# A change to a kernel

A Trainium2 kernel in Tile for eight cores. Each change is traced through the code before it is run; then its result is given, and at the end why.

## The inputs

From the reference program:

~~~python
D_MODEL = 1024
BATCH = 1
SEQ = 1024
DEPTH = 1
CHUNK = 64
SGU_BLOCK = 128
SGU_WIDTH = D_MODEL
SGU_GROUPS = 8
SGU_GROUP_DIM = SGU_WIDTH // SGU_GROUPS
RWKV_HEAD = 64
RWKV_WIDTH = D_MODEL
RWKV_HEADS = RWKV_WIDTH // RWKV_HEAD
DECAY_LORA = max(32, int(round(1.8 * D_MODEL ** 0.5 / 32)) * 32)
ICLR_LORA = max(32, int(round(1.8 * D_MODEL ** 0.5 / 32)) * 32)
GATE_LORA = max(32, int(round(0.6 * D_MODEL ** 0.8 / 32)) * 32)
D_FF = int(round(8 * D_MODEL / 3 / 128)) * 128
CONV_WIDTH = 3
LN_EPS = 1e-5
GN_EPS = 64e-5
ALPHA = (2.0 * DEPTH) ** 0.25
BETA = (8.0 * DEPTH) ** -0.25
SHIFT_W = 3 * RWKV_WIDTH + DECAY_LORA + ICLR_LORA + GATE_LORA
IN_COLS = 2 * SGU_WIDTH + SHIFT_W + 2 * D_MODEL
IN_SPLITS = [SGU_WIDTH, 2 * SGU_WIDTH, 2 * SGU_WIDTH + SHIFT_W]
RWKV_SPLITS = [RWKV_WIDTH, 2 * RWKV_WIDTH, 3 * RWKV_WIDTH, 3 * RWKV_WIDTH + DECAY_LORA,
               3 * RWKV_WIDTH + DECAY_LORA + ICLR_LORA]
_first_inputs = setup_float32
~~~

The reference program's inputs, by name, type and shape, before any split over the cores:

~~~text
x: bfloat16 [1, 1024, 1024]
ln_in_g: bfloat16 [1024]
ln_in_b: bfloat16 [1024]
w_in: bfloat16 [1, 1024, 7456]
b_gate: bfloat16 [1, 2048]
mu_shift: bfloat16 [1, 3360]
sgu_ln_g: bfloat16 [1, 1024]
sgu_ln_b: bfloat16 [1, 1024]
w_s: bfloat16 [1, 8, 128, 128]
b_s: bfloat16 [1, 8, 128]
w0: bfloat16 [1, 1024]
w2: bfloat16 [1, 64, 1024]
a0: bfloat16 [1, 1024]
a2: bfloat16 [1, 64, 1024]
g2: bfloat16 [1, 160, 1024]
k_k: bfloat16 [1, 1024]
k_a: bfloat16 [1, 1024]
r_k: bfloat16 [1, 16, 64]
lnx_g: bfloat16 [1, 1024]
lnx_b: bfloat16 [1, 1024]
w_o: bfloat16 [1, 1024, 1024]
ln1_g: bfloat16 [1, 1024]
ln1_b: bfloat16 [1, 1024]
w_up: bfloat16 [1, 1024, 5376]
conv_w: bfloat16 [1, 3, 2688]
conv_b: bfloat16 [1, 2688]
w_down: bfloat16 [1, 2688, 1024]
ln2_g: bfloat16 [1, 1024]
ln2_b: bfloat16 [1, 1024]
~~~

## The kernel

This version passes the check below.

~~~python
import numpy as np
import ml_dtypes
from concourse import mybir
import concourse.bass as bass
from concourse.libnrt import PhysicalAddress
from concourse.replica_groups import get_dma_mask_from_physical, logical_to_physical_core_id
F32 = mybir.dt.float32
BF = mybir.dt.bfloat16
AF = mybir.ActivationFunctionType
ALU = mybir.AluOpType
ALPHA = 2.0 ** 0.25
LN_EPS = 1e-5
GN_EPS = 64e-5
CDEC = 0.6065306597126334
ALL8 = ("core_a", "core_b", "hbm")
NF = 21
DFF = 2688
def input_shard_spec():
    s = {k: (None, ALL8) for k in ("sgu_ln_g", "sgu_ln_b", "w0", "a0", "k_k", "k_a", "lnx_g", "lnx_b")}
    s.update({k: (None, None, ALL8) for k in ("w2", "a2", "g2")})
    s["w_s"] = (None, ALL8, None, None)
    s["b_s"] = (None, ALL8, None)
    s["r_k"] = (None, ALL8, None)
    s["x"] = (None, ALL8, None)
    return s
def _tables():
    i = np.arange(128)
    p, t = i[:, None], i[None, :]
    same = (p // 64) == (t // 64)
    s64, t64 = p % 64, np.arange(64)[None, :]
    cols = [
        s64 < t64, s64 <= t64,
        s64 == t64,
        same,
        (s64 == t64) - 1.0 / 64,
    ]
    for l in range(6):
        cols.append((s64 == t64) | (((s64 >> (l + 1)) == (t64 >> (l + 1))) & (((s64 >> l) & 1) == 0) & (((t64 >> l) & 1) == 1)))
    cols.append((s64 == t64) | (((s64 >> 1) == (t64 >> 1)) & ((s64 & 1) == 1) & ((t64 & 1) == 0)))
    cols = [np.broadcast_to(np.asarray(c, dtype=np.float32), (128, c.shape[1])) for c in cols]
    return np.ascontiguousarray(np.concatenate(cols, 1)).astype(ml_dtypes.bfloat16)
def kernel(tc, ins, outs):
    nc = tc.nc
    out = outs[0]
    V, A, G, P, S = nc.vector, nc.scalar, nc.gpsimd, nc.tensor, nc.sync
    groups = [list(range(8))]
    def load(o, i):
        return S.dma_start(out=o, in_=i if isinstance(i, bass.AP) else i[tuple(slice(None) for _ in i.shape)])
    import contextlib
    import itertools
    es = contextlib.ExitStack()
    with es:
        es.enter_context(tc.manual_schedule(engines={mybir.EngineType.Pool, mybir.EngineType.SP}))
        cst = es.enter_context(tc.sbuf_pool(name="cst", bufs=1))
        pj = es.enter_context(tc.psum_pool(name="pj", bufs=2))
        pr = es.enter_context(tc.psum_pool(name="pr", bufs=4))
        pz = es.enter_context(tc.psum_pool(name="pz", bufs=2))
        late = es.enter_context(tc.sbuf_pool(name="late", bufs=1))
        ph1 = contextlib.ExitStack()
        wts = ph1.enter_context(tc.sbuf_pool(name="wts", bufs=1))
        per = ph1.enter_context(tc.sbuf_pool(name="per", bufs=1))
        tmp = ph1.enter_context(tc.sbuf_pool(name="tmp", bufs=2))
        def PJ(dt=F32, shape=(128, 512)):
            return pj.tile(list(shape), dt, name="pjt", tag="pj")
        def PR(dt=F32, shape=(128, 512)):
            return pr.tile(list(shape), dt, name="prt", tag="pr")
        def PZ(shape=(128, 64)):
            return pz.tile(list(shape), F32, name="pzt", tag="pz")
        x2 = ins["x"][0]
        pA = cst.tile([128, 128], BF, name="pA")
        pB = cst.tile([128, 128], BF, name="pB")
        pC = cst.tile([128, 128], BF, name="pC")
        pD = cst.tile([128, 128], BF, name="pD")
        for t in (pA, pD, pC, pB):
            V.memset(t[:], 0.0)
        ident = cst.tile([128, 128], BF, name="ident")
        G.memset(ident[:], 0.0)
        G.affine_select(out=ident[:], in_=ident[:], pattern=[[1, 128]], compare_op=ALU.not_equal, fill=1.0, base=0, channel_multiplier=-1)
        cmask = cst.tile([128, 512], BF, name="cmask")
        G.memset(cmask[:], 1.0)
        G.memset(cmask[:].rearrange("p (n t) -> p n t", t=64)[:, :, 0:1], 0.0)
        nhalf = cst.tile([128, 16], F32, name="nhalf")
        G.memset(nhalf[:], -0.5)
        ones1 = cst.tile([128, 128], BF, name="ones1")
        G.memset(ones1[:], 1.0)
        wi = ins["w_in"][0].rearrange("(k p) c -> p k c", p=128)
        wp = {}
        wA = late.tile([128, 8, 768], BF, name="wA")
        wAf = wA[:].rearrange("p k c -> p (k c)")
        def part(o, n):
            return wAf[:, o:o + 8 * n].rearrange("p (k c) -> p k c", k=8)
        wpl = {"k": part(2304, 128), "r": part(3328, 128), "v": part(4352, 128)}
        def load_w(nm, base):
            t = wpl[nm] if nm in wpl else wts.tile([128, 8, 128], BF, name="w_" + nm)
            load(t[:], wi[:, :, bass.ds(pid_s * 128 + base, 128)])
            wp[nm] = t
        xo = tmp.tile([128, 1024], BF, name="xo", tag="big", bufs=12)
        for q in range(2):
            A.dma_start(out=xo[:, q * 512:(q + 1) * 512], in_=x2[:, q * 512:(q + 1) * 512])
        A.dma_start(out=pD[0:8, :], in_=ins["ln_in_g"].rearrange("(a b) -> a b", a=8))
        A.dma_start(out=pD[8:16, :], in_=ins["ln_in_b"].rearrange("(a b) -> a b", a=8))
        wlora = part(0, 288)
        LOFF = 2048 + 3072
        load(wlora[:], wi[:, :, LOFF:LOFF + 288])
        load(pA[3:5, :], ins["mu_shift"][0, 3072:3328].rearrange("(s c) -> s c", s=2))
        load(pA[5:6, 0:32], ins["mu_shift"][:, 3328:3360])
        pid_s = S.partition_id()
        load(pA[0:3, :], ins["mu_shift"][0, 0:3072].rearrange("(s c) -> s c", s=3)[:, bass.ds(pid_s * 128, 128)])
        A.dma_start(out=pA[6:7, :], in_=ins["a0"][:, :])
        A.dma_start(out=pA[7:8, :], in_=ins["k_k"][:, :])
        A.dma_start(out=pA[8:9, :], in_=ins["k_a"][:, :])
        A.dma_start(out=pA[9:10, :], in_=ins["w0"][:, :])
        load_w("k", 2048 + 1024)
        load_w("r", 2048)
        def gate_write(ap, dep):
            A.activation(ap, dep, AF.Copy)
        pcol = cst.tile([128, 64], F32, name="pcol")
        pcd = cst.tile([128, 16], F32, name="pcd")
        pcb = cst.tile([128, 84], F32, name="pcb")
        dv = cst.tile([128, 16], F32, name="dv")
        C = lambda i: pcol[:, i:i + 1]
        D = lambda i: dv[:, i:i + 1]
        def cols(dst, src, lo, hi):
            ps = PR(BF, (128, 128))
            P.transpose(ps[:], src[:], ident[:])
            V.tensor_copy(dst[:, lo:hi], ps[:, lo:hi])
            return ps
        def ln_piece(st, src, q, w=256):
            for i in range(q, q + (2 if w == 512 else 1)):
                V.bn_stats(st[:, i, :], src[:, i * 256:(i + 1) * 256])
        def ln_done(st, n, pool, pfx):
            mv_ = pool.tile([128, 2], F32, name=pfx + "mv")
            V.bn_aggr(mv_[:], st[:].rearrange("p a b -> p (a b)"))
            rs = pool.tile([128, 1], F32, name=pfx + "rs")
            V.tensor_scalar_add(rs[:], mv_[:, 1:2], LN_EPS)
            G.tensor_tensor(rs[:], rs[:], nhalf[:, 0:1], op=ALU.pow)
            return mv_, rs
        def ln_stats(src, pool, pfx):
            st = pool.tile([128, 2, 6], F32, name=pfx + "st")
            for q in range(2):
                V.bn_stats(st[:, q, :], src[:, q * 512:(q + 1) * 512])
            return ln_done(st, 2, pool, pfx)
        xg = [per.tile([128, 9, 4, 128], BF, name="xg%d" % q) for q in range(2)]
        for q in range(2):
            G.memset(xg[q][:, 0, :, 127:128], 0.0)
        lg0 = per.tile([128, 8, 128], BF, name="lg0")
        lg1 = per.tile([128, 8, 256], BF, name="lg1")
        rst = per.tile([128, 8, 48], F32, name="rst")
        mk = cst.tile([128, 8, 128], BF, name="mk")
        cc = ph1.enter_context(tc.collective(replica_groups=groups, shared_outs=[xg[0][:, 1:9], xg[1][:, 1:9], lg0[:], lg1[:], rst[:], mk[:]], sems=6))
        xs = [tmp.tile([128, 4, 128], BF, name="xs%d" % q, tag="s", bufs=13) for q in range(2)]
        xn = per.tile([128, 1024], BF, name="xn")
        cols(pcd, pD, 0, 16)
        mvo, rso = ln_stats(xo[:], per, "lo")
        for q in range(2):
            V.tensor_scalar(xn[:, q * 512:(q + 1) * 512], xo[:, q * 512:(q + 1) * 512], mvo[:, 0:1], rso[:], op0=ALU.subtract, op1=ALU.mult)
            ps = [PR(BF, (128, 256)) for _ in range(2)]
            for k4 in range(4):
                k = q * 4 + k4
                P.transpose(ps[k4 % 2][:, k4 // 2 * 128:(k4 // 2 + 1) * 128], xn[:, k * 128:(k + 1) * 128], ident[:])
            for k4 in range(4):
                k = q * 4 + k4
                src = ps[k4 % 2][:, k4 // 2 * 128:(k4 // 2 + 1) * 128]
                if k % 2 == 0:
                    A.activation(xs[q][:, k4, :], src, AF.Identity, scale=pcd[:, k:k + 1], bias=pcd[:, 8 + k:9 + k])
                else:
                    V.tensor_scalar(xs[q][:, k4, :], src, pcd[:, k:k + 1], pcd[:, 8 + k:9 + k], op0=ALU.mult, op1=ALU.add)
        incs = [cc.remote_dma_broadcast_einops(xg[q][:, 1:9].rearrange("p r k t -> p r (k t)"), xs[q][:].rearrange("p k t -> p (k t)"), remote_sem=cc.sems[q], repeat="R p f -> S p R f") for q in range(2)]
        for q in range(2):
            cc.wait_inc(cc.sems[q], incs[q], acquire=[xg[q][:, 1:9]])
        gate_write(wpl["v"][:, 0, 0:1], xs[1][:, 3, 0:1])
        load_w("v", 2048 + 2048)
        tab = cst.tile([128, 832], BF, name="tab")
        load(tab[:], nc.inline_tensor(_tables(), name="tabs"))
        w2p = cst.tile([128, 128], BF, name="w2p")
        a2p = cst.tile([128, 128], BF, name="a2p")
        V.memset(w2p[64:128, :], 0.0)
        V.memset(a2p[0:64, :], 0.0)
        load(w2p[0:64, :], ins["w2"][0])
        load(a2p[64:128, :], ins["a2"][0])
        g2a = cst.tile([128, 128], BF, name="g2a")
        g2b = cst.tile([32, 128], BF, name="g2b")
        load(g2a[:], ins["g2"][0, 0:128, :])
        load(g2b[:], ins["g2"][0, 128:160, :])
        load(pC[9:10, :], ins["r_k"].rearrange("a h c -> a (h c)"))
        load(pC[10:11, :], ins["lnx_g"])
        load(pC[11:12, :], ins["lnx_b"])
        load(pC[12:14, :], ins["b_gate"][0].rearrange("(s c) -> s c", s=2)[:, bass.ds(pid_s * 128, 128)])
        load(pC[14:15, :], ins["sgu_ln_g"])
        load(pC[33:41, :], ins["ln1_g"].rearrange("o (a b) -> (o a) b", a=8))
        load(pC[41:49, :], ins["ln1_b"].rearrange("o (a b) -> (o a) b", a=8))
        wsr = cst.tile([128, 128], BF, name="wsr")
        load(wsr[:], ins["w_s"][0, 0])
        sgb = cst.tile([128, 128], BF, name="sgb")
        load(sgb[:], ins["sgu_ln_b"][:, :].broadcast_to([128, 128]))
        bsr = cst.tile([1, 128], BF, name="bsr")
        load(bsr[:], ins["b_s"][0])
        load(pB[0:63, :], ins["conv_w"][0].rearrange("w (a b) -> (w a) b", b=128))
        load(pB[63:84, :], ins["conv_b"].rearrange("o (a b) -> (o a) b", b=128))
        def load_bc(dst, nm):
            src = ins[nm].rearrange("(o c) -> o c", o=1) if len(ins[nm].shape) == 1 else ins[nm][:, :]
            load(dst, src.broadcast_to([128, 1024]))
        wo = late.tile([128, 8, 1024], BF, name="wo")
        wur = ins["w_up"][0].rearrange("(k p) c -> p k c", p=128)
        wdr = ins["w_down"][0].rearrange("(f p) c -> p f c", p=128)
        wor = ins["w_o"][0].rearrange("(k p) c -> p k c", p=128)
        wupt = {}
        FCH = 3
        def load_up(pool, c, hv, dep=None):
            t = pool.tile([128, 8, FCH * 128], BF, name="wup%d_%d" % (c, hv))
            if dep is not None:
                G.tensor_copy(t[:, :, 0:1], dep)
            o = hv * DFF + c * FCH * 128
            for q in range(2):
                load(t[:, q * 4:(q + 1) * 4, :], wur[:, q * 4:(q + 1) * 4, o:o + FCH * 128])
            for j in range(FCH):
                wupt[(hv, c * FCH + j)] = (t, j)
        def load_up4():
            for hv in (1, 0):
                o = hv * DFF + 4 * FCH * 128
                t = wA[:, :, hv * 384:(hv + 1) * 384]
                for q in range(2):
                    load(t[:, q * 4:(q + 1) * 4, :], wur[:, q * 4:(q + 1) * 4, o:o + FCH * 128])
                for j in range(FCH):
                    wupt[(hv, 4 * FCH + j)] = (t, j)
        def late_w(dep):
            t = wts.tile([128, 8, 128], BF, name="w_sv")
            G.tensor_copy(t[:, :, 0:1], dep)
            load(t[:], wi[:, :, bass.ds(pid_s * 128 + 1024, 128)])
            wp["sv"] = t
            load_w("gb", 2048 + 3360 + 1024)
            load_w("u", 0)
            load_w("ga", 2048 + 3360)
        def prefetch():
            for q in range(4):
                load(wo[:, q * 2:(q + 1) * 2, :], wor[:, q * 2:(q + 1) * 2, :])
            for c in range(4):
                load_up(late, c, 1)
                load_up(late, c, 0)
            load_up4()
        msk = tab[:, 0:128].rearrange("p (e t) -> p e t", e=2)
        id64 = tab[:, 128:192]
        bone = tab[:, 192:320]
        cmat = tab[:, 320:384]
        moff = tab[:, 384:768].rearrange("p (l t) -> p l t", l=6)
        moff0t = tab[:, 768:832]
        def cols_A():
            ps = cols(pcol, pA, 0, 9)
            V.tensor_scalar(dv[:, 12:13], ps[:, 9:10], 0.5, None, op0=ALU.mult)
            V.tensor_scalar(dv[:, 0:6], pcol[:, 0:6], -1.0, 1.0, op0=ALU.mult, op1=ALU.add)
            V.tensor_scalar(dv[:, 6:7], C(6), 0.5, None, op0=ALU.mult)
            V.tensor_scalar(dv[:, 7:8], C(8), 0.5, None, op0=ALU.mult)
            V.tensor_scalar(dv[:, 8:9], C(8), -0.5, 1.0, op0=ALU.mult, op1=ALU.add)
        def cols_C():
            cols(pcol, pC, 9, 49)
            V.tensor_scalar(dv[:, 9:11], pcol[:, 12:14], 0.5, None, op0=ALU.mult)
            V.tensor_scalar(dv[:, 11:12], C(14), 0.5, None, op0=ALU.mult)
            cols(pcb, pB, 0, 84)
        T5 = 512
        NS = 13
        def proj(w, hf, m=128):
            ps = PJ()
            for k in range(8):
                P.matmul(ps[0:m, :], lhsT=w(k), rhs=xg[k // 4][:, 1 + hf * 4:5 + hf * 4, k % 4, :], start=k == 0, stop=k == 7)
            return ps
        def proj_g(w, hf):
            ps = PJ()
            for k in range(8):
                P.matmul(ps[:], lhsT=w(k), rhs=xg[k // 4][:, 1 + hf * 4:5 + hf * 4, k % 4, :], start=k == 0, stop=k == 7)
                if k % 2 and k < 7:
                    yield
            return ps
        last = {}
        def shift_mix(nm, w, i, hf, m=128):
            ps = proj(w, hf, m)
            o = tmp.tile([128, T5], BF, name="mx_" + nm)
            A.activation(o[0:m, :], ps[0:m, :], AF.Identity, scale=dv[0:m, i:i + 1])
            V.scalar_tensor_tensor(o[0:m, 1:T5], ps[0:m, 0:T5 - 1], pcol[0:m, i:i + 1], o[0:m, 1:T5], op0=ALU.mult, op1=ALU.add)
            if hf == 0:
                lt = per.tile([128, 1], F32, name="lt_" + nm)
                V.tensor_scalar(lt[0:m, :], ps[0:m, T5 - 1:T5], pcol[0:m, i:i + 1], None, op0=ALU.mult)
                last[nm] = lt
            else:
                V.tensor_tensor(o[0:m, 0:1], o[0:m, 0:1], last[nm][0:m, :], op=ALU.add)
            return o
        def c3(t):
            return t.rearrange("p (n t) -> p n t", t=64)
        def blk2(ps, n, lhs, rhs, start=True, stop=True):
            for h in range(2):
                sl = slice(64 * h, 64 * h + 64)
                P.matmul(ps(sl), lhsT=lhs(sl), rhs=rhs(sl), start=start, stop=stop, tile_position=(64 * h, 64 * h))
        Zt = per.tile([128, 17, 64], BF, name="Zt")
        V.memset(Zt[:, 0, :], 0.0)
        sgv = per.tile([128, 8, 128], BF, name="sgv")
        stv = per.tile([128, 8, 6], F32, name="stv")
        mixT = per.tile([128, 1024], BF, name="mixT")
        lo = per.tile([128, 3, 128], BF, name="lo")
        pid_d = V.partition_id()
        LC = ((0, 128), (128, 128), (256, 32))
        def lora_own():
            ps = PJ()
            V.memset(ps[:, 258:387], 0.0)
            for j, (c0, m) in enumerate(LC):
                for k in range(8):
                    P.matmul(ps[0:m, j * 129 + 1:j * 129 + 129], lhsT=wlora[:, k, c0:c0 + m], rhs=xs[k // 4][:, k % 4, :], start=k == 0, stop=k == 7)
            warm = PR()
            for _ in range(9):
                P.matmul(warm[:], lhsT=ident[:], rhs=xn[:, 0:512], start=True, stop=True)
            xpv = per.tile([128, 8], BF, name="xpv")
            for q in range(2):
                V.tensor_copy(xpv[:, q * 4:(q + 1) * 4], xg[q][:, bass.ds(pid_d, 1), :, 127].rearrange("p o k -> p (o k)"))
            for j, (c0, m) in enumerate(LC):
                for k in range(8):
                    P.matmul(ps[0:m, j * 129:j * 129 + 1], lhsT=wlora[:, k, c0:c0 + m], rhs=xpv[:, k:k + 1], start=k == 0, stop=k == 7)
            ts = []
            for j in range(3):
                t = tmp.tile([128, 128], BF, name="lt%d" % j, tag="s", bufs=NS)
                V.tensor_scalar(t[:], ps[:, j * 129 + 1:j * 129 + 129], dv[:, 3 + j:4 + j], None, op0=ALU.mult)
                V.scalar_tensor_tensor(t[:], ps[:, j * 129:j * 129 + 128], pcol[:, 3 + j:4 + j], t[:], op0=ALU.mult, op1=ALU.add)
                if j == 0:
                    A.activation(lo[0:64, 0, :], t[0:64, :], AF.Tanh)
                    V.tensor_copy(lo[64:128, 0, :], t[64:128, :])
                else:
                    A.activation(t[:], t[:], AF.Tanh, scale=0.5)
                    V.tensor_scalar(lo[:, j, :], t[:], 0.25, 0.25, op0=ALU.mult, op1=ALU.add)
            inc0 = cc.remote_dma_broadcast_einops(lg0[:], lo[:, 0, :], remote_sem=cc.sems[2], repeat="R p f -> S p R f")
            inc1 = cc.remote_dma_broadcast_einops(lg1[:], lo[:, 1:3, :].rearrange("p a b -> p (a b)"), remote_sem=cc.sems[3], repeat="R p f -> S p R f")
            cc.wait_inc(cc.sems[2], inc0, acquire=[lg0[:]])
            cc.wait_inc(cc.sems[3], inc1, acquire=[lg1[:]])
        def bc_t(ap, n=8, w=64):
            return ap.unsqueeze(1).broadcast_to([128, n, w])
        def bc_n(ap, n=8, w=64):
            return ap.unsqueeze(2).broadcast_to([128, n, w])
        mixed = {}
        def rkv_proj(hf):
            for nm, i in (("k", 1), ("r", 0), ("v", 2)):
                mixed[nm, hf] = shift_mix(nm, lambda k: wp[nm][:, k, :], i, hf)
                yield
        def lgs(hf, j, m=128):
            if j == 0:
                return lg0[0:m, hf * 4:(hf + 1) * 4, :]
            return lg1[0:m, hf * 4:(hf + 1) * 4, (j - 1) * 128:j * 128]
        add_, mul_, khs = {}, {}, {}
        def fill(hf):
            pgb = yield from proj_g(lambda k: wp["gb"][:, k, :], hf)
            tgb = tmp.tile([128, T5], BF, name="tgb", tag="s", bufs=NS)
            A.activation(tgb[:], pgb[:], AF.Tanh, scale=0.5, bias=D(10))
            yield
            psg = PJ()
            P.matmul(psg[:], lhsT=g2a[:], rhs=lgs(hf, 1), start=True, stop=False)
            P.matmul(psg[:], lhsT=g2b[:], rhs=lgs(hf, 2, 32), start=False, stop=True)
            gg = tmp.tile([128, T5], BF, name="gg", tag="s", bufs=NS)
            V.scalar_tensor_tensor(gg[:], tgb[:], 1.0, psg[:], op0=ALU.add, op1=ALU.mult)
            mul_[hf] = tmp.tile([128, T5], BF, name="mul")
            V.tensor_scalar(mul_[hf][:], gg[:], C(10), None, op0=ALU.mult)
            yield
            rkr = tmp.tile([128, T5], BF, name="rkr", tag="s", bufs=NS)
            V.scalar_tensor_tensor(rkr[:], mixed["r", hf][:], C(9), khs[hf][:], op0=ALU.mult, op1=ALU.mult)
            yield
            psb = PJ()
            P.matmul(psb[:], lhsT=bone, rhs=rkr[:], start=True, stop=True)
            bn = tmp.tile([128, T5], BF, name="bn")
            V.tensor_tensor(bn[:], mixed["v", hf][:], psb[:], op=ALU.mult)
            V.scalar_tensor_tensor(bn[:], bn[:], C(11), gg[:], op0=ALU.add, op1=ALU.mult)
            yield
            pu = yield from proj_g(lambda k: wp["u"][:, k, :], hf)
            ug = tmp.tile([128, T5], BF, name="ug", tag="s", bufs=NS)
            A.activation(ug[:], pu[:], AF.Gelu)
            yield
            pga = yield from proj_g(lambda k: wp["ga"][:, k, :], hf)
            tga = tmp.tile([128, T5], BF, name="tga", tag="s", bufs=NS)
            A.activation(tga[:], pga[:], AF.Tanh, scale=0.5, bias=D(9))
            yield
            while "norm" not in front:
                yield
            V.scalar_tensor_tensor(ug[:], tga[:], 1.0, ug[:], op0=ALU.add, op1=ALU.mult)
            psz = PJ()
            for b in range(4):
                blk = hf * 4 + b
                P.matmul(psz[:, b * 128:(b + 1) * 128], lhsT=sgv[:, blk, :], rhs=wsT[:], start=True, stop=True)
            zz = tmp.tile([128, T5], BF, name="zz")
            V.scalar_tensor_tensor(zz[:].rearrange("p (b t) -> p b t", b=4), psz[:].rearrange("p (b t) -> p b t", b=4), D(11),
                                   Cz[:].unsqueeze(1).broadcast_to([128, 4, 128]), op0=ALU.mult, op1=ALU.add)
            yield
            V.tensor_tensor(zz[:], zz[:], ug[:], op=ALU.mult)
            V.tensor_tensor(zz[:], zz[:], bn[:], op=ALU.add)
            add_[hf] = zz
        def last_pe():
            return next(i for i in reversed(nc.cur_bb.bb.instructions) if i.engine == mybir.EngineType.PE)
        def warm_up(n):
            with tc.issue_after(last_pe()):
                ps = PR()
                for _ in range(n):
                    P.matmul(ps[:], lhsT=ident[:], rhs=wo[:, 0, 0:512], start=True, stop=True)
        kst = {}
        zdone = {0}
        def tok(src, rhs, nm):
            ps = PR()
            for n in range(8):
                blk2(lambda s: ps[s, n * 64:(n + 1) * 64], n, lambda s: src(s, n), lambda s: rhs[s, :])
            return ps
        def key_stage(hf):
            kx, vx = mixed["k", hf], mixed["v", hf]
            kr = tmp.tile([128, T5], BF, name="kr", tag="s", bufs=NS)
            V.tensor_scalar(kr[:], kx[:], C(7), None, op0=ALU.mult)
            sq = tmp.tile([128, T5], BF, name="sq", tag="s", bufs=NS)
            V.tensor_tensor(sq[:], kr[:], kr[:], op=ALU.mult)
            yield
            pss = PZ()
            for n in range(8):
                blk2(lambda s: pss[s, n:n + 1], n, lambda s: sq[s, n * 64:(n + 1) * 64], lambda s: ones1[s, 0:1])
            gam = tmp.tile([128, 8], F32, name="gam")
            V.tensor_scalar(gam[:], pss[:, 0:8], 1e-24, None, op0=ALU.max)
            V.reciprocal(gam[:], gam[:])
            gn = tmp.tile([128, 8], BF, name="gn")
            V.tensor_scalar(gn[:], gam[:], -1.0, None, op0=ALU.mult)
            mg = tmp.tile([128, 8, 2, 64], BF, name="mg", tag="big", bufs=12)
            for e in range(2):
                G.tensor_tensor(mg[:, :, e, :], bc_t(msk[:, e, :]), bc_n(gn[:]), op=ALU.mult)
            yield
            Vt = tmp.tile([128, 8, 64], BF, name="Vt")
            ps = tok(lambda s, n: vx[s, n * 64:(n + 1) * 64], cmat, "v")
            A.activation(Vt[:], c3(ps[:]), AF.Copy)
            kst[hf] = (kr, gn, mg, Vt)
            yield
        pro, kfs = {}, {}
        side_done = {}
        def prologue(hf):
            kx, rx = mixed["k", hf], mixed["r", hf]
            kr = kst[hf][0]
            psz = PR()
            P.matmul(psz[:], lhsT=w2p[:], rhs=lgs(hf, 0), start=True, stop=True)
            th = tmp.tile([128, T5], F32, name="th", bufs=1)
            A.activation(th[:], psz[:], AF.Tanh, scale=0.5, bias=D(12))
            psa = PR()
            P.matmul(psa[:], lhsT=a2p[:], rhs=lgs(hf, 0), start=True, stop=True)
            tha = tmp.tile([128, T5], BF, name="tha", tag="s", bufs=NS)
            A.activation(tha[:], psa[:], AF.Tanh, scale=0.5, bias=D(6))
            V.tensor_scalar(th[:], th[:], 1.0, -0.5 * CDEC, op0=ALU.add, op1=ALU.mult)
            cu = tmp.tile([128, T5], F32, name="cu", bufs=1)
            V.tensor_tensor_scan(cu[:], cmask[:], th[:], 0.0, op0=ALU.mult, op1=ALU.add)
            ic = tmp.tile([128, T5], BF, name="ic", tag="s", bufs=NS)
            G.tensor_scalar(ic[:], tha[:], 0.5, 0.5, op0=ALU.mult, op1=ALU.add)
            kf = tmp.tile([128, T5], BF, name="kf", tag="s", bufs=NS)
            G.tensor_scalar(kf[:], tha[:], D(7), D(8), op0=ALU.mult, op1=ALU.add)
            kfs[hf] = kf
            yield
            yield
            E1 = tmp.tile([128, 8, 66], BF, name="E1")
            V.memset(E1[:, :, 1:2], 1.0)
            E2 = tmp.tile([128, T5], BF, name="E2")
            PC = tmp.tile([128, 8], F32, name="PC")
            be = tmp.tile([128, T5], BF, name="be")
            V.tensor_tensor(be[:], kr[:], ic[:], op=ALU.mult)
            A.activation(E1[:, :, 2:66], c3(cu[:]), AF.Exp)
            A.activation(E2[:], cu[:], AF.Exp, scale=-1.0)
            yield
            A.activation(PC[:], c3(cu[:])[:, :, 63], AF.Exp)
            AR = tmp.tile([128, 8, 2, 64], BF, name="AR", tag="big", bufs=12)
            V.tensor_tensor(AR[:, :, 0, :], c3(kr[:]), E1[:, :, 1:65], op=ALU.mult)
            V.tensor_tensor(AR[:, :, 1, :], c3(rx[:]), E1[:, :, 2:66], op=ALU.mult)
            V.tensor_tensor(be[:], be[:], E2[:], op=ALU.mult)
            yield
            kh = tmp.tile([128, T5], BF, name="kh")
            khs[hf] = kh
            kt = tmp.tile([128, T5], BF, name="kt")
            NA = tmp.tile([128, 8, 2, 64], BF, name="NA", tag="big", bufs=12)
            Rr = tmp.tile([128, 8, 128], BF, name="Rr", tag="big", bufs=12)
            Bt = tmp.tile([128, 8, 64], BF, name="Bt")
            Kt = tmp.tile([128, 8, 64], BF, name="Kt")
            pro[hf] = (PC, AR, be, kh, kt, E2, NA, Rr, Bt, Kt)
        def pair(dst, st_, AR, mask):
            for q in range(2):
                ps = PR()
                for n4 in range(4):
                    n = q * 4 + n4
                    blk2(lambda s: ps[s, n4 * 128:(n4 + 1) * 128], n, lambda s: st_[s, n * 64:(n + 1) * 64], lambda s: AR[s, n, :, :])
                V.tensor_tensor(dst[:, q * 4:(q + 1) * 4].rearrange("p n e t -> p n (e t)"), ps[:].rearrange("p (n e) -> p n e", n=4), mask(q), op=ALU.mult)
        def side(hf):
            while hf not in pro:
                yield
            PC, AR, be, kh, kt, E2, NA, Rr, Bt, Kt = pro[hf]
            kr, gn, mg, Vt = kst[hf]
            kx = mixed["k", hf]
            kf = kfs[hf]
            V.tensor_tensor(kh[:], kx[:], kf[:], op=ALU.mult)
            V.tensor_tensor(kt[:], kh[:], E2[:], op=ALU.mult)
            yield
            ps = tok(lambda s, n: AR[s, n, 0, :], id64, "a")
            A.activation(Rr[:, :, 0:64], c3(ps[:]), AF.Copy)
            yield
            pair(NA, kt, AR, lambda q: tab[:, 0:128].unsqueeze(1).broadcast_to([128, 4, 128]))
            yield
            ps = tok(lambda s, n: be[s, n * 64:(n + 1) * 64], id64, "b")
            V.tensor_tensor(Bt[:], c3(ps[:]), bc_n(gn[:]), op=ALU.mult)
            yield
            ps = tok(lambda s, n: kt[s, n * 64:(n + 1) * 64], id64, "k")
            A.activation(Kt[:], c3(ps[:]), AF.Copy)
            yield
            ps = PR()
            for n in range(8):
                blk2(lambda s: ps[s, n * 64:(n + 1) * 64], n, lambda s: NA[s, n, 0, :], lambda s: Vt[s, n, :])
            A.activation(Rr[:, :, 64:128], c3(ps[:]), AF.Copy)
            side_done[hf] = True
        def rwkv_half(hf):
            t0 = hf * T5
            PC, AR, be, kh, kt, E2, NA, Rr, Bt, Kt = pro[hf]
            kr, gn, mg, Vt = kst[hf]
            QA = tmp.tile([128, 8, 2, 64], BF, name="QA", tag="big", bufs=12)
            pair(QA, be, AR, lambda q: mg[:, q * 4:(q + 1) * 4].rearrange("p n e t -> p n (e t)"))
            V.tensor_tensor(QA[:, :, 0, :], QA[:, :, 0, :], bc_t(id64), op=ALU.add)
            yield
            L = tmp.tile([128, 8, 64], BF, name="L")
            ps = tok(lambda s, n: QA[s, n, 0, :], id64, "l")
            A.activation(L[:], c3(ps[:]), AF.Copy)
            Tt = tmp.tile([128, 8, 64], BF, name="Tt0", tag="s", bufs=NS)
            V.tensor_tensor(Tt[:], QA[:, :, 0, :], bc_t(moff[:, 0, :]), op=ALU.mult)
            yield
            Tm = tmp.tile([128, 8, 64], BF, name="Tm0", tag="s", bufs=NS)
            V.tensor_tensor(Tm[:], L[:], bc_t(moff0t), op=ALU.mult)
            for l in range(1, 6):
                yield
                W = tmp.tile([128, 8, 64], BF, name="W%d" % (l % 2), tag="s", bufs=NS)
                ps = PR()
                for n in range(8):
                    blk2(lambda s: ps[s, n * 64:(n + 1) * 64], n, lambda s: L[s, n, :], lambda s: Tt[s, n, :])
                V.tensor_tensor(W[:], c3(ps[:]), bc_t(moff[:, l, :]), op=ALU.mult)
                yield
                Tt2 = tmp.tile([128, 8, 64], BF, name="Tt%d" % (l % 2), tag="s", bufs=NS)
                ps = PR()
                for n in range(8):
                    o_ = lambda s: ps[s, n * 64:(n + 1) * 64]
                    blk2(o_, n, lambda s: Tm[s, n, :], lambda s: W[s, n, :])
                A.activation(Tt2[:], c3(ps[:]), AF.Copy)
                if l < 5:
                    Tm2 = tmp.tile([128, 8, 64], BF, name="Tm%d" % (l % 2), tag="s", bufs=NS)
                    ps = PR()
                    for n in range(8):
                        o_ = lambda s: ps[s, n * 64:(n + 1) * 64]
                        blk2(o_, n, lambda s: W[s, n, :], lambda s: Tm[s, n, :])
                    A.activation(Tm2[:], c3(ps[:]), AF.Copy)
                    Tm = Tm2
                Tt = Tt2
            while hf not in side_done:
                yield
            yield
            X = tmp.tile([128, 8, 128], BF, name="X", tag="big", bufs=12)
            for q in range(2):
                ps = PR()
                for n4 in range(4):
                    n = q * 4 + n4
                    blk2(lambda s: ps[s, n4 * 128:(n4 + 1) * 128], n, lambda s: Tt[s, n, :], lambda s: Rr[s, n, :])
                A.activation(X[:, q * 4:(q + 1) * 4, :], ps[:].rearrange("p (n e) -> p n e", n=4), AF.Copy)
            yield
            MT = tmp.tile([128, 8, 64], BF, name="MT")
            ps = PR()
            for n in range(8):
                o_ = lambda s: ps[s, n * 64:(n + 1) * 64]
                blk2(o_, n, lambda s: X[s, n, 0:64], lambda s: Bt[s, n, :], True, False)
                blk2(o_, n, lambda s: id64[s, :], lambda s: id64[s, :], False, True)
            A.activation(MT[:], c3(ps[:]), AF.Copy)
            yield
            RA = tmp.tile([128, 8, 64], BF, name="RA")
            ps = PR()
            for n in range(8):
                blk2(lambda s: ps[s, n * 64:(n + 1) * 64], n, lambda s: X[s, n, 0:64], lambda s: QA[s, n, 1, :])
            V.tensor_tensor(RA[:], c3(ps[:]), AR[:, :, 1, :], op=ALU.add)
            yield
            def outputs(n0, n1):
                while hf not in add_:
                    yield
                w_, tl = (n1 - n0) * 64, slice(t0 + n0 * 64, t0 + n1 * 64)
                hs_ = slice(n0 * 64, n1 * 64)
                psy = PR()
                for n in range(n0, n1):
                    o_ = lambda s: psy[s, (n - n0) * 64:(n - n0 + 1) * 64]
                    blk2(o_, n, lambda s: X[s, n, 64:128], lambda s: QA[s, n, 1, :], True, False)
                    blk2(o_, n, lambda s: Vt[s, n, :], lambda s: NA[s, n, 1, :], False, False)
                    blk2(o_, n, lambda s: Zt[s, hf * 8 + n, :], lambda s: RA[s, n, :], False, True)
                y = tmp.tile([128, T5], BF, name="y", tag="s", bufs=NS)
                A.activation(y[:, 0:w_], psy[:, 0:w_], AF.Copy)
                if n0:
                    warm_up(3)
                yield
                ysq = tmp.tile([128, T5], BF, name="ysq", tag="s", bufs=NS)
                V.tensor_tensor(ysq[:, 0:w_], y[:, 0:w_], y[:, 0:w_], op=ALU.mult)
                psv = PZ()
                for n in range(n1 - n0):
                    blk2(lambda s: psv[s, n:n + 1], n, lambda s: ysq[s, n * 64:(n + 1) * 64], lambda s: ones1[s, 0:1])
                rsd = tmp.tile([128, 8], F32, name="rsd")
                r_ = rsd[:, 0:n1 - n0]
                V.tensor_scalar(r_, psv[:, 0:n1 - n0], 1.0 / 64, GN_EPS, op0=ALU.mult, op1=ALU.add)
                G.tensor_tensor(r_, r_, nhalf[:, 0:n1 - n0], op=ALU.pow)
                V.tensor_tensor(y[:, 0:w_], y[:, 0:w_], mul_[hf][:, hs_], op=ALU.mult)
                if n0:
                    warm_up(5)
                yield
                Dg = tmp.tile([128, 8, 64], BF, name="Dg", tag="s", bufs=NS)
                V.tensor_tensor(Dg[:, 0:n1 - n0, :], bc_t(id64, n1 - n0), bc_n(r_, n1 - n0), op=ALU.mult)
                psr = PR()
                P.matmul(psr[:, 0:w_], lhsT=bone, rhs=Dg[:, 0:n1 - n0, :].rearrange("p a b -> p (a b)"), start=True, stop=True)
                V.tensor_tensor(y[:, 0:w_], y[:, 0:w_], psr[:, 0:w_], op=ALU.mult)
                V.tensor_tensor(mixT[:, tl], y[:, 0:w_], add_[hf][:, hs_], op=ALU.add)
                if n0:
                    warm_up(9)
            early = None
            for n in range(8):
                g = hf * 8 + n
                if g == 15:
                    break
                while g not in zdone:
                    yield
                ps = PZ()
                o_ = lambda s: ps[s, 0:64]
                blk2(o_, n, lambda s: Bt[s, n, :], lambda s: X[s, n, 64:128], True, False)
                blk2(o_, n, lambda s: Kt[s, n, :], lambda s: Vt[s, n, :], False, False)
                blk2(o_, n, lambda s: MT[s, n, :], lambda s: Zt[s, g, :], False, True)
                V.tensor_scalar(Zt[:, g + 1, :], ps[:, 0:64], PC[:, n:n + 1], None, op0=ALU.mult)
                zdone.add(g + 1)
                if hf == 1 and n == 4:
                    early = outputs(0, 5)
                if early is not None:
                    next(early, None)
                yield
            if early is None:
                yield from outputs(0, 8)
            else:
                yield from itertools.zip_longest(early, outputs(5, 8))
        def sgu_v(hf):
            ps = PJ()
            for b in range(4):
                blk = hf * 4 + b
                for k in range(8):
                    P.matmul(ps[:, b * 128:(b + 1) * 128], lhsT=xg[k // 4][:, 1 + blk, k % 4, :], rhs=wp["sv"][:, k, :], start=k == 0, stop=k == 7)
                if b < 3:
                    yield
            A.activation(sgv[:, hf * 4:(hf + 1) * 4, :].rearrange("p a b -> p (a b)"), ps[:], AF.Gelu)
            for b in range(4):
                V.bn_stats(stv[:, hf * 4 + b, :], sgv[:, hf * 4 + b, :])
        wsT = per.tile([128, 128], BF, name="wsT")
        Cz = per.tile([128, 128], F32, name="Cz")
        def sgu_consts():
            ps = PR(BF, (128, 128))
            P.transpose(ps[:], wsr[:], ident[:])
            V.tensor_copy(wsT[:], ps[:])
            V.memset(wsT[64:128, 0:64], 0.0)
            ps = PR(F32, (128, 128))
            P.matmul(ps[:], lhsT=sgb[:], rhs=wsT[:], start=True, stop=False)
            P.matmul(ps[:], lhsT=ones1[0:1, :], rhs=bsr[:], start=False, stop=True)
            V.tensor_scalar(Cz[:], ps[:], 0.5, None, op0=ALU.mult)
        cols_A()
        lora_own()
        late_w(lg1[:, :, 0:1])
        for _ in rkv_proj(0):
            pass
        for _ in key_stage(0):
            pass
        pr0 = prologue(0)
        next(pr0)
        lp0 = last_pe()
        for _ in pr0:
            pass
        ra = rwkv_half(0)
        for _ in range(2):
            next(ra)
        with tc.issue_after(lp0):
            for _ in rkv_proj(1):
                pass
        def half1():
            yield from key_stage(1)
            yield from prologue(1)
            yield
            yield from rwkv_half(1)
        lnb0 = [tmp.tile([128, 1024], BF, name="lnb0", tag="big", bufs=12) for _ in range(2)]
        load_bc(lnb0[0][:], "ln_in_g")
        load_bc(lnb0[1][:], "ln_in_b")
        prefetch()
        xa = cst.tile([128, 1024], F32, name="xa")
        def sgu_front():
            cols_C()
            yield from sgu_v(0)
            yield
            yield from sgu_v(1)
            inc = cc.remote_dma_broadcast_einops(rst[:], stv[:].rearrange("p a b -> p (a b)"), remote_sem=cc.sems[4], repeat="R p f -> S p R f")
            cc.wait_inc(cc.sems[4], inc, acquire=[rst[:]])
            front["done"] = True
            yield
            sgu_consts()
            yield
        front = {}
        mvv = per.tile([128, 8, 2], F32, name="mvv")
        rsv = per.tile([128, 8], F32, name="rsv")
        def sgu_stats():
            while "done" not in front:
                yield
            for _ in range(2):
                yield
            for b in range(8):
                V.bn_aggr(mvv[:, b, :], rst[:, :, b * 6:(b + 1) * 6])
            V.tensor_scalar(rsv[:], mvv[:, :, 1], LN_EPS, None, op0=ALU.add)
            G.tensor_tensor(rsv[:], rsv[:], nhalf[:, 0:8], op=ALU.pow)
            for blk in range(8):
                if blk % 2 == 0:
                    yield
                G.tensor_scalar(sgv[:, blk, :], sgv[:, blk, :], mvv[:, blk, 0:1], rsv[:, blk:blk + 1], op0=ALU.subtract, op1=ALU.mult)
            front["norm"] = True
        def run(gens):
            lp = last_pe()
            live = list(gens)
            rnd = 0
            while live:
                for it in list(live):
                    g_, st_, ev, filler = it
                    if rnd >= st_ and (rnd - st_) % ev == 0:
                        try:
                            for _ in range(1):
                                with tc.issue_after(lp) if filler else contextlib.nullcontext():
                                    next(g_)
                        except StopIteration:
                            live.remove(it)
                        if not filler:
                            lp = last_pe()
                rnd += 1
        def fills():
            yield from sgu_front()
            yield from fill(0)
            yield
            G.tensor_tensor(xa[:], xn[:], lnb0[0][:], op=ALU.mult)
            G.tensor_tensor(xa[:], xa[:], lnb0[1][:], op=ALU.add)
            yield from fill(1)
        run([(ra, 0, 1, False), (half1(), 0, 1, False), (side(0), 0, 1, False), (side(1), 0, 1, False), (sgu_stats(), 0, 1, False), (fills(), 3, 1, True)])
        inc = cc.remote_dma_broadcast_einops(mk[:], mixT[:].rearrange("p (s f) -> p s f", s=8), remote_sem=cc.sems[5], rearrange="R p s f -> s p R f")
        cc.wait_inc(cc.sems[5], inc, acquire=[mk[:]])
        ph1.close()
        per = es.enter_context(tc.sbuf_pool(name="per2", bufs=1, reuse_waits="tile"))
        load_up(per, 5, 1, mk[:, :, 0:1])
        load_up(per, 5, 0)
        wdn = per.tile([128, NF, 1024], BF, name="wdn")
        lnbc = per.tile([128, 4, 1024], BF, name="lnbc")
        tmp = es.enter_context(tc.sbuf_pool(name="tmp2", bufs=3))
        h1 = per.tile([128, 1024], F32, name="h1", tag="hh")
        l1st = per.tile([128, 4, 6], F32, name="l1st")
        for c0, w in ((0, 512), (512, 256), (768, 256)):
            ps = PR()
            for k in range(8):
                P.matmul(ps[:, 0:w], lhsT=mk[:, k, :], rhs=wo[:, k, c0:c0 + w], start=k == 0, stop=k == 7)
            V.scalar_tensor_tensor(h1[:, c0:c0 + w], xa[:, c0:c0 + w], ALPHA, ps[:, 0:w], op0=ALU.mult, op1=ALU.add)
            ln_piece(l1st, h1, c0 // 256, w)
        warm_up(8)
        mv1, rs1 = ln_done(l1st, 4, per, "l1")
        nb1 = per.tile([128, 1], F32, name="nb1")
        x1n = per.tile([128, 1024], BF, name="x1n")
        V.tensor_scalar(nb1[:], mv1[:, 0:1], rs1[:], -1.0, op0=ALU.mult, op1=ALU.mult)
        V.tensor_scalar(x1n[:, 0:512], h1[:, 0:512], mv1[:, 0:1], rs1[:], op0=ALU.subtract, op1=ALU.mult)
        A.activation(x1n[:, 512:1024], h1[:, 512:1024], AF.Identity, scale=rs1[:], bias=nb1[:])
        x1T = per.tile([128, 8, 130], BF, name="x1T")
        for q in range(2):
            ps = [PR(BF, (128, 256)) for _ in range(2)]
            for k4 in range(4):
                k = q * 4 + k4
                P.transpose(ps[k4 % 2][:, k4 // 2 * 128:(k4 // 2 + 1) * 128], x1n[:, k * 128:(k + 1) * 128], ident[:])
            for k4 in range(4):
                k = q * 4 + k4
                src = ps[k4 % 2][:, k4 // 2 * 128:(k4 // 2 + 1) * 128]
                if k % 2:
                    A.activation(x1T[:, k, 2:130], src, AF.Identity, scale=C(33 + k), bias=C(41 + k))
                else:
                    V.tensor_scalar(x1T[:, k, 2:130], src, C(33 + k), C(41 + k), op0=ALU.mult, op1=ALU.add)
        hs = per.tile([128, 16], BF, name="hs")
        V.tensor_copy(hs[:].rearrange("p (k t) -> p k t", k=8), x1T[:, :, 128:130])
        hr = per.tile([128, 9, 16], BF, name="hr")
        V.memset(hr[:, 0, :], 0.0)
        with tc.collective(replica_groups=groups, shared_outs=[hr[:, 1:9, :]], sems=1) as cc:
            (recv,) = cc.sems
            inc = cc.remote_dma_broadcast_einops(hr[:, 1:9, :], hs[:], remote_sem=recv, repeat="R p f -> S p R f")
            cc.wait_inc(recv, inc, acquire=[hr[:, 1:9, :]])
        pid_v = V.partition_id()
        V.tensor_copy(x1T[:, :, 0:2], hr[:, bass.ds(pid_v, 1), :].rearrange("p o (k t) -> p (o k) t", k=8))
        load_up(per, 6, 1, hr[:, 1:9, 0:1])
        load_up(per, 6, 0)
        for c in range(7):
            load(wdn[:, c * 3:(c + 1) * 3, :], wdr[:, c * 3:(c + 1) * 3, :])
        for i, nm in enumerate(("ln1_g", "ln1_b", "ln2_g", "ln2_b")):
            load_bc(lnbc[:, i, :], nm)
        yall = [per.tile([128, 8, w_], BF, name="yall%d" % q) for q, w_ in enumerate((256, 256, 512))]
        for t in yall:
            G.memset(t[:], 0.0)
        x1r = per.tile([128, 1024], F32, name="x1r")
        G.tensor_tensor(x1r[:], x1n[:], lnbc[:, 0, :], op=ALU.mult)
        G.tensor_tensor(x1r[:], x1r[:], lnbc[:, 1, :], op=ALU.add)
        vT = per.tile([128, NF, 128], BF, name="vT")
        hT = per.tile([128, NF, 128], BF, name="hT")
        W_ = lambda i, f: pcb[:, i * NF + f:i * NF + f + 1]
        def wsl(hv, f, k):
            t, j = wupt[(hv, f)]
            return t[:, k, j * 128:(j + 1) * 128]
        def val(f):
            ps = PJ(F32, (128, 128))
            for k in range(8):
                P.matmul(ps[:], lhsT=wsl(1, f, k), rhs=x1T[:, k, 2:130], start=k == 0, stop=k == 7)
            A.activation(vT[:, f, :], ps[:], AF.Copy)
        def gate(f):
            ps = PR(F32, (128, 130))
            for k in range(8):
                P.matmul(ps[:], lhsT=wsl(0, f, k), rhs=x1T[:, k, :], start=k == 0, stop=k == 7)
            t = tmp.tile([128, 128], F32, name="cv")
            A.activation(t[:], ps[:, 2:130], AF.Identity, scale=W_(2, f), bias=W_(3, f))
            V.scalar_tensor_tensor(t[:], ps[:, 1:129], W_(1, f), t[:], op0=ALU.mult, op1=ALU.add)
            V.scalar_tensor_tensor(t[:], ps[:, 0:128], W_(0, f), t[:], op0=ALU.mult, op1=ALU.add)
            ge = tmp.tile([128, 128], BF, name="ge")
            A.activation(ge[:], t[:], AF.Gelu)
            V.tensor_tensor(hT[:, f, :], ge[:], vT[:, f, :], op=ALU.mult)
        LEAD = 6
        for f in range(LEAD):
            val(f)
        for f in range(NF):
            gate(f)
            if f + LEAD < NF:
                val(f + LEAD)
        h2 = per.tile([128, 1024], F32, name="h2", tag="hh")
        l2st = per.tile([128, 4, 6], F32, name="l2st")
        lp = None
        for i, (c0, w) in enumerate(((0, 512), (512, 256), (768, 256))):
            ps = PZ((128, 512)) if i < 2 else PR()
            for f in range(NF):
                with tc.issue_after(lp) if i and f >= NF - 6 else contextlib.nullcontext():
                    P.matmul(ps[:, 0:w], lhsT=hT[:, f, :], rhs=wdn[:, f, c0:c0 + w], start=f == 0, stop=f == NF - 1)
            lp = last_pe()
            V.scalar_tensor_tensor(h2[:, c0:c0 + w], x1r[:, c0:c0 + w], ALPHA, ps[:, 0:w], op0=ALU.mult, op1=ALU.add)
            ln_piece(l2st, h2, c0 // 256, w)
        mv2, rs2 = ln_done(l2st, 4, per, "l2")
        yo = per.tile([128, 1024], BF, name="yo")
        halves = [slice(0, 256), slice(256, 512), slice(512, 1024)]
        nb2 = per.tile([128, 1], F32, name="nb2")
        V.tensor_scalar(nb2[:], mv2[:, 0:1], rs2[:], -1.0, op0=ALU.mult, op1=ALU.mult)
        c2 = halves[2]
        hn = per.tile([128, 512], BF, name="hn")
        A.activation(hn[:], h2[:, c2], AF.Identity, scale=rs2[:], bias=nb2[:])
        for cs in halves[:2]:
            V.scalar_tensor_tensor(h2[:, cs], h2[:, cs], mv2[:, 0:1], lnbc[:, 2, cs], op0=ALU.subtract, op1=ALU.mult)
            V.scalar_tensor_tensor(yo[:, cs], h2[:, cs], rs2[:], lnbc[:, 3, cs], op0=ALU.mult, op1=ALU.add)
        V.tensor_tensor(hn[:], hn[:], lnbc[:, 2, c2], op=ALU.mult)
        V.tensor_tensor(yo[:, c2], hn[:], lnbc[:, 3, c2], op=ALU.add)
        with tc.collective(replica_groups=groups, shared_outs=[t[:] for t in yall], sems=3) as cc:
            for arm in tc.SwitchCoreId([mybir.EngineType.Pool], n=128):
                rank = arm.logical % 8
                home = arm.logical - rank
                to = logical_to_physical_core_id(home, arm.node_id_4)
                pa = PhysicalAddress.from_phys(to, node_id=arm.node_id_4)
                for q, cs in enumerate(halves):
                    cc.remote_dma(yall[q][:, rank, :], yo[:, cs], remote_sem=cc.sems[q], pid=pa.pnc, routing_id=pa.rid, dma_engine_mask=get_dma_mask_from_physical(arm.pa.phys, to))
                if rank == 0:
                    n_in = sum(get_dma_mask_from_physical(logical_to_physical_core_id(home + r, arm.node_id_4), to).bit_count() for r in range(8))
                    for q in range(3):
                        cc.wait_inc(cc.sems[q], n_in, acquire=[yall[q][:]])
        for q, cs in enumerate(halves):
            S.dma_start(out=out[0, :, cs].rearrange("(r p) f -> p r f", p=128), in_=yall[q][:])
~~~

## The check

Each version is built for the chip and then run in the instruction-level simulator with its race detector on. The run must end, and the outputs must be finite and agree with the reference within bounds. A version can fail by a data race, a semaphore race, a deadlock, NaN or inf, wrong values, a read of memory that it has not written, or a refusal by the build. The simulator fills memory that was never written with NaN and refuses most reads of bytes that still belong to an earlier tile. Tile gives a tile its slot at its first write; tiles of one tag take their slots in the order in which the code first writes them, while other ready work may be reordered; a deadlock over slots is found when the kernel is built.

## Change 1, to the kernel above

~~~diff
--- before.py
+++ after.py
@@ -81,6 +81,8 @@
         G.memset(cmask[:].rearrange("p (n t) -> p n t", t=64)[:, :, 0:1], 0.0)
         nhalf = cst.tile([128, 16], F32, name="nhalf")
         G.memset(nhalf[:], -0.5)
+        epsc = cst.tile([128, 1], F32, name="epsc")
+        G.memset(epsc[:], GN_EPS)
         ones1 = cst.tile([128, 128], BF, name="ones1")
         G.memset(ones1[:], 1.0)
         wi = ins["w_in"][0].rearrange("(k p) c -> p k c", p=128)
@@ -567,8 +569,6 @@
             V.tensor_tensor(RA[:], c3(ps[:]), AR[:, :, 1, :], op=ALU.add)
             yield
             def outputs(n0, n1):
-                while hf not in add_:
-                    yield
                 w_, tl = (n1 - n0) * 64, slice(t0 + n0 * 64, t0 + n1 * 64)
                 hs_ = slice(n0 * 64, n1 * 64)
                 psy = PR()
@@ -584,25 +584,46 @@
                 yield
                 ysq = tmp.tile([128, T5], BF, name="ysq", tag="s", bufs=NS)
                 V.tensor_tensor(ysq[:, 0:w_], y[:, 0:w_], y[:, 0:w_], op=ALU.mult)
-                psv = PZ()
-                for n in range(n1 - n0):
-                    blk2(lambda s: psv[s, n:n + 1], n, lambda s: ysq[s, n * 64:(n + 1) * 64], lambda s: ones1[s, 0:1])
-                rsd = tmp.tile([128, 8], F32, name="rsd")
-                r_ = rsd[:, 0:n1 - n0]
-                V.tensor_scalar(r_, psv[:, 0:n1 - n0], 1.0 / 64, GN_EPS, op0=ALU.mult, op1=ALU.add)
-                G.tensor_tensor(r_, r_, nhalf[:, 0:n1 - n0], op=ALU.pow)
-                V.tensor_tensor(y[:, 0:w_], y[:, 0:w_], mul_[hf][:, hs_], op=ALU.mult)
-                if n0:
-                    warm_up(5)
-                yield
-                Dg = tmp.tile([128, 8, 64], BF, name="Dg", tag="s", bufs=NS)
-                V.tensor_tensor(Dg[:, 0:n1 - n0, :], bc_t(id64, n1 - n0), bc_n(r_, n1 - n0), op=ALU.mult)
-                psr = PR()
-                P.matmul(psr[:, 0:w_], lhsT=bone, rhs=Dg[:, 0:n1 - n0, :].rearrange("p a b -> p (a b)"), start=True, stop=True)
-                V.tensor_tensor(y[:, 0:w_], y[:, 0:w_], psr[:, 0:w_], op=ALU.mult)
-                V.tensor_tensor(mixT[:, tl], y[:, 0:w_], add_[hf][:, hs_], op=ALU.add)
-                if n0:
-                    warm_up(9)
+                if hf == 0:
+                    psv = PZ()
+                    for n in range(n1 - n0):
+                        blk2(lambda s: psv[s, n:n + 1], n, lambda s: ysq[s, n * 64:(n + 1) * 64], lambda s: ones1[s, 0:1])
+                    rsd = tmp.tile([128, 8], F32, name="rsd")
+                    r_ = rsd[:, 0:n1 - n0]
+                    V.tensor_scalar(r_, psv[:, 0:n1 - n0], 1.0 / 64, GN_EPS, op0=ALU.mult, op1=ALU.add)
+                    G.tensor_tensor(r_, r_, nhalf[:, 0:n1 - n0], op=ALU.pow)
+                    yield
+                    while hf not in mul_:
+                        yield
+                    V.tensor_tensor(y[:, 0:w_], y[:, 0:w_], mul_[hf][:, hs_], op=ALU.mult)
+                    yield
+                    yield
+                    Dg = tmp.tile([128, 8, 64], BF, name="Dg", tag="s", bufs=NS)
+                    V.tensor_tensor(Dg[:, 0:n1 - n0, :], bc_t(id64, n1 - n0), bc_n(r_, n1 - n0), op=ALU.mult)
+                    psr = PR()
+                    P.matmul(psr[:, 0:w_], lhsT=bone, rhs=Dg[:, 0:n1 - n0, :].rearrange("p a b -> p (a b)"), start=True, stop=True)
+                    V.tensor_tensor(y[:, 0:w_], y[:, 0:w_], psr[:, 0:w_], op=ALU.mult)
+                    yield
+                    while hf not in add_:
+                        yield
+                    V.tensor_tensor(mixT[:, tl], y[:, 0:w_], add_[hf][:, hs_], op=ALU.add)
+                else:
+                    psv = PR()
+                    P.matmul(psv[:, 0:w_], lhsT=bone, rhs=ysq[:, 0:w_], start=True, stop=True)
+                    while hf not in add_:
+                        yield
+                    rl = tmp.tile([128, 320], F32, name="rl")
+                    A.activation(rl[:, 0:w_], psv[:, 0:w_], AF.Ln, scale=1.0 / 64, bias=epsc[:])
+                    rsd = tmp.tile([128, T5], BF, name="rsdw", tag="s", bufs=NS)
+                    A.activation(rsd[:, 0:w_], rl[:, 0:w_], AF.Exp, scale=-0.5)
+                    V.tensor_tensor(y[:, 0:w_], y[:, 0:w_], mul_[hf][:, hs_], op=ALU.mult)
+                    if n0:
+                        warm_up(5)
+                    yield
+                    V.tensor_tensor(y[:, 0:w_], y[:, 0:w_], rsd[:, 0:w_], op=ALU.mult)
+                    V.tensor_tensor(mixT[:, tl], y[:, 0:w_], add_[hf][:, hs_], op=ALU.add)
+                    if n0:
+                        warm_up(9)
             early = None
             for n in range(8):
                 g = hf * 8 + n
@@ -713,7 +734,7 @@
                     g_, st_, ev, filler = it
                     if rnd >= st_ and (rnd - st_) % ev == 0:
                         try:
-                            for _ in range(1):
+                            for _ in range(2 if rnd >= 13 and rnd % 2 else 1):
                                 with tc.issue_after(lp) if filler else contextlib.nullcontext():
                                     next(g_)
                         except StopIteration:
@@ -728,6 +749,8 @@
             G.tensor_tensor(xa[:], xn[:], lnb0[0][:], op=ALU.mult)
             G.tensor_tensor(xa[:], xa[:], lnb0[1][:], op=ALU.add)
             yield from fill(1)
+            lnw = per.tile([128, 1], F32, name="lnw")
+            A.activation(lnw[:], epsc[:], AF.Ln)
         run([(ra, 0, 1, False), (half1(), 0, 1, False), (side(0), 0, 1, False), (side(1), 0, 1, False), (sgu_stats(), 0, 1, False), (fills(), 3, 1, True)])
         inc = cc.remote_dma_broadcast_einops(mk[:], mixT[:].rearrange("p (s f) -> p s f", s=8), remote_sem=cc.sems[5], rearrange="R p s f -> s p R f")
         cc.wait_inc(cc.sems[5], inc, acquire=[mk[:]])
~~~

### Trace

1. Hunks in order.
 - `epsc`, [128,1] F32 in `cst`, memset on Pool.
 - `outputs` loses its leading `while hf not in add_`.
 - For `hf == 0`, the body is the old one split by yields, with waits on `mul_` and `add_`.
 - For `hf == 1`, `psv` becomes a PR bank filled by one `bone` matmul. New tiles are `rl` ([128,320] F32, `tmp`, own tag, bufs=2) and `rsdw` (tag "s"). Ln and Exp replace the pow.
 - `run` takes two steps per generator in odd rounds from 13.
 - `fills` ends with `lnw` in `per`, written by an Ln.

2. `epsc` and the operands. `G.memset(epsc[:], GN_EPS)` precedes every reader in the code and Tile tracks the dependency. `bias=epsc[:]` is a [128,1] F32 pointer operand, a form the Trainium skill's ScalarE page allows. `psv` is read from PSUM by ScalarE, also legal, and `rl` and `rsdw` are in SBUF. `lnw` has no reader. `per` inside `fills` still names the first pool while `run` executes.

3. Arithmetic for half 1. `bone` is 1 where two channels share a 64-channel head. So `psv[c,t]` is the sum of squares for that head and token, on every channel. Then exp(-0.5·ln(s/64+eps)) equals (s/64+eps)^-0.5. The logarithm's argument is at least 6.4e-4, hence finite. The old route also rounded the factor to bf16 through `Dg`. Widths are 320 for `outputs(0, 5)` and 192 for `outputs(5, 8)`; `rl` holds both. No value fault appears.

4. Round schedule. One step per round through 12, then 13: two, 14: one, 15: two.
 - `ra` has its `n` loop at steps 15 to 22, ending in round 18. It writes `y` and `ysq` in round 19, multiplies by `mul_` in round 20, makes `Dg` in round 21, then waits on `add_`.
 - `fills` starts in round 3. `mul_[0]` comes at its step 14, round 15; `add_[0]` at step 26, round 23; `add_[1]` at step 43, round 34.
 - `half1` reaches n=0 at step 25, round 20. `zdone` has held 8 since round 18. n=4 is in round 23, the break in round 25.

 Does a reader get emitted before its writer? `mul_[hf]` is entered and written in one step, and `add_[hf] = zz` follows both additions. `khs[1]` is written by `side(1)` in round 7 and read by `fill(1)` in round 27. `sgu_stats` sets "norm" in round 15; `fill(0)` needs it in round 22. `X` in half 1 is emitted in round 18, and `side_done[1]` is set in round 12. All orders hold.

5. `Zt` reads. `early` is created at n=4, after `Zt[:, 13, :]`, and reads 8 to 12. The second call starts after the break at g=15, when index 15 exists. Half 0 emits `psy` after its loop. Closed by `zdone.add(g + 1)` following the write.

6. PR slots, four. The early `psv` now stays open until `add_[1]`. After it come the late `psy`, the tile of `warm_up(3)` and the late `psv`: three more. The next PR tile is `warm_up(5)`, emitted after both Ln reads in round 35. `ra` took its last PR tile in round 21. A four-deep ring suffices, so no deadlock follows here.

7. Tag "s", 13 slots. Counting first writes in code order: half 0's `y` is the 51st and `Dg` the 54th; half 1's early `y` is the 56th and late `y` the 58th. `fill(1)` takes 60 to 64 and the two `rsdw` are 65 and 66. After the 56th only ten more are first written, and the other twelve slots can serve them once the tiles before it are done. The 51st is last read in round 24, before the 64th is first written in round 33. No wait cycle. `rl` has two tiles for two slots. In tag "big", the fifteenth tile, `X` of half 1, comes after the last read of `AR` of half 0 in round 13.

8. Space. Is there room for `rl`? Bytes per partition, each tile rounded up to 32, first phase after the change:
 - `cst`: pA to pD 1024, ident 256, cmask 1024, nhalf 64, ones1 256, pcol 256, pcd 64, pcb 352, dv 64, mk 2048, tab 1664, w2p and a2p 512, g2a and g2b 512, wsr, sgb and bsr 768, xa 4096, epsc 32: 12992.
 - `late`: wA 12288, wo 16384, eight wup tiles of 6144 = 49152: 77824.
 - `wts`: sv, gb, u, ga: 8192 (k, r, v lie in wA).
 - `per`: xg 18432, lg0 2048, lg1 4096, rst 1536, three LN tiles 128, xn 2048, three lt 96, Zt 2176, sgv 2048, stv 192, mixT 2048, lo 768, xpv 32, wsT 256, Cz 512, mvv 64, rsv 32, lnw 32: 36544.
 - `tmp`: big 24576, s 13312, mx 6144, mul, bn and zz 6144, gam and gn 128, Vt 2048, th and cu 4096, E1 2112, E2 2048, PC 64, be, kh and kt 6144, Bt and Kt 4096, L, MT and RA 6144, rsd 64, rl 2560: 79680.

 Sum: 12992 + 77824 + 8192 + 36544 + 79680 = 215232.

9. The limit. The Trainium skill's SBUF page gives 224 KiB active less 16 KiB of descriptor scratch, about 208 KiB, which is 212992. The new total is 2240 bytes above it. Cross-check on the passing code: remove `rl` 2560, `epsc` 32 and `lnw` 32, giving 212608, which fits with 384 bytes over. So the count agrees with the kernel that passes, and its headroom cannot hold `rl`.

10. Does anything give space back? `rsd` keeps its tag through half 0. `Dg` and `rsdw` lie in tag "s", whose slot count is unchanged. The old `psv` was PSUM. All five pools are open together until `ph1.close()`, after `run`. Nothing offsets the growth.

11. Weighing. Schedule, slots, operands and arithmetic all close. The remaining finding is capacity: the two-slot F32 `rl` tag pushes the first-phase pools past the usable partition, and this is met at build, before any instruction runs. The uncertainty is the exact usable figure, stated as approximate, and how the unseen allocator packs. The forecast is a refusal for lack of space.

Verdict before the run: the build refuses it (chance of passing: 36 in 100).

### Result

The version was refused by the build.

~~~text
ValueError: Not enough space for pool "tmp" with 77.8125 kb per partition, max_allocated=0 in MemoryType.SB. There was 75.46875 kb per partition left
Pool allocated at kernel.py:72
~~~

## Trying a fix

Steps 8 to 10 found this. The refused pool "tmp" asks 77.8125 kb, step 8's 79680 bytes; 75.46875 kb, or 77280 bytes, were left. The excess is 2400 bytes. `rl` adds 2560, so without its own two slots "tmp" needs 77120 and fits by 160. Step 9's limit was 160 too generous.

~~~diff
--- before.py
+++ after.py
@@ -433,5 +433,5 @@
             psz = PR()
             P.matmul(psz[:], lhsT=w2p[:], rhs=lgs(hf, 0), start=True, stop=True)
-            th = tmp.tile([128, T5], F32, name="th", bufs=1)
+            th = tmp.tile([128, T5], F32, name="th", tag="th", bufs=1)
             A.activation(th[:], psz[:], AF.Tanh, scale=0.5, bias=D(12))
             psa = PR()
@@ -613,5 +613,5 @@
                     while hf not in add_:
                         yield
-                    rl = tmp.tile([128, 320], F32, name="rl")
+                    rl = tmp.tile([128, 320], F32, name="rl", tag="th", bufs=1)
                     A.activation(rl[:, 0:w_], psv[:, 0:w_], AF.Ln, scale=1.0 / 64, bias=epsc[:])
                     rsd = tmp.tile([128, T5], BF, name="rsdw", tag="s", bufs=NS)
~~~

`rl` needs 1280 bytes and borrows the 2048-byte slot of `th`, so "tmp" falls to 77120 of 77280 bytes. The slot's users come in the order `th` of half 0, `th` of half 1, early `rl`, late `rl`. Each is last read by a scan or an Exp emitted before the next first write, so one slot should not deadlock. The remaining risk is a fault in the new schedule or the held PR bank, which the refusal hid; steps 4, 6 and 7 speak against it. Chance of passing: 83 in 100.

The patched version passed the check.

The pass confirms that the patched pools fit and that the schedule completes in the simulator; the patched version was not run on a chip. The patch cures the shortage. It gives up the second `rl` slot: the late Ln now waits for the early Exp, both on ScalarE. The explicit `tag="th"` in `prologue` was not tested alone, so whether it is needed is not proven. The tries' numbers hold on recount.

## Why change 1 failed

The deciding rule comes from the message: a pool's padded tags, each times its slots, must fit in what the pools opened beside it leave free. The new 32-byte tiles `epsc` and `lnw` also lower that figure, but alone they would have fitted. Before the change 77344 bytes were free for a need of 77120, and no tile of `tmp` had the name `rl`.

On a chip. The build refuses this version, so no program exists and nothing reaches a chip.

The trace in hindsight. The forecast was right. Steps 8 and 9 decided it: the count of `tmp` equals the message's figure to the byte.

Step 9 is false in two numbers. "2240 bytes above it" should be 2400, since 79680 − 77280 = 2400. "384 bytes over" should be 224, since the passing code has 77344 bytes free for 77120. The other four pools, recounted, give 135552 bytes as step 8 has them. With 77280 left, that implies 212832 usable, 160 under the 212992 taken from the SBUF page's approximate figure; the printed lines do not show where those 160 bytes go.

The doubt in step 11 over the usable figure is thus settled. The refusal left the findings of steps 3 to 7 untested. The patched version passed with the change's schedule and arithmetic kept, which agrees with their conclusions but does not prove each round or tile count.

To carry over. When a change adds a tile under a new name to a pool in a nearly full SBUF phase, add up padded bytes times bufs for every tag of the pools open together. A tile put under an existing tag adds no bytes when it is no larger than that tag's largest tile and the slot count stays the same. It must then wait for the last use of the tile whose slot it takes.
